# Hybrid linear-attention layer with routed experts and a gated embedding

A Trainium2 kernel in raw Bass, and a series of changes to it. Each change is traced through the code, then its result is given.

The kernel mixes prompt and sample tokens with gated linear attention and HGRN heads, then runs a top-4 routed expert layer, a per-layer embedding gate and a final norm. Each engine has its own instruction stream, and every cross-engine order comes from a counted semaphore. The sync engine streams each expert's weights as 12 units through `ring`, refilling a unit once `u_used` shows the PE has read it. The PE works in the eight banks of `ps`, the scalar and vector engines empty those banks, and `rows_added` counts the vector engine's adds of combined expert pairs into `hT`. Experts with more than `SLOTS` rows are finished by `overflow_blocks`, after which the last expert pair is combined and the gate matmuls run.

## The inputs

The reference program's inputs, by name, type and shape:

~~~text
x_prompt: float32 [1, 256, 1024]
x_sample: float32 [8, 4, 1024]
p_prompt: float32 [1, 1, 256, 256]
p_sample: float32 [1, 8, 4, 256]
state_gla: float32 [1, 8, 4, 64, 128]
state_hgrn: float32 [1, 8, 4, 128, 128]
g_mix: float32 [1, 1024]
w_in: float32 [1, 1024, 3600]
w_gk2: float32 [1, 16, 256]
b_gk2: float32 [1, 256]
gn_gla: float32 [1, 128]
lb_logits: float32 [2, 512]
gn_hgrn: float32 [1, 128]
w_out: float32 [1, 1024, 1024]
g_ffn: float32 [1, 1024]
w_router: float32 [1, 1024, 32]
b_router: float32 [1, 32]
w_gu: float32 [1, 32, 1024, 2048]
b_gu: float32 [1, 32, 2048]
w_dn: float32 [1, 32, 1024, 1024]
b_dn: float32 [1, 32, 1024]
g_ple: float32 [1, 1024]
w_ple_gate: float32 [1, 1024, 1024]
w_ple_proj: float32 [1, 256, 1024]
g_final: float32 [1024]
~~~

## The kernel

This version passes the check below. Parts that the changes do not touch are left out, as marked.

~~~python
from contextlib import ExitStack
import concourse.bass as bass
from concourse import mybir
F32 = mybir.dt.float32
I32 = mybir.dt.int32
U32 = mybir.dt.uint32
ALU = mybir.AluOpType
ACT = mybir.ActivationFunctionType
AX_X = mybir.AxisListType.X
P = 128
BANK = 512
EPS = 1e-6
SLOTS = 64
SWIGLU_LIMIT = 7.0
SWIGLU_ALPHA = 1.702
GLA_NORMALIZER = 16.0
CHUNK = 64
class Links:
    def __init__(self, eng, sem, base=0):
        self.eng, self.sem, self.base, self.n = eng, sem, base, 0
    def add(self, ins):
        self.n += 1
        ins.then_inc(self.sem, 1)
    def wait(self):
        self.eng.wait_ge(self.sem, self.base + self.n)
def build(nc, io, out):
    D = io["x_prompt"].shape[2]
    L = io["x_prompt"].shape[1]
    SB, SL = io["x_sample"].shape[:2]
    S = SB * SL
    T = L + S
    E = io["w_router"].shape[2]
    FF = io["w_dn"].shape[2]
    PLE = io["w_ple_proj"].shape[1]
    GH, GK, GV = io["state_gla"].shape[2:]
    HH, HK, HV = io["state_hgrn"].shape[2:]
    RANK = io["w_gk2"].shape[1]
    KD = D // P
    KF = FF // P
    TT = L // P
    NT = TT + 1
    NCH = L // CHUNK
    PAIRS = GH * GK // P
    HEADS = GH + HH
    KU = PAIRS + HH
    TOPK = 4
    BLOCKS = -(-T // SLOTS)
# ... lines 48 to 50 left out
    G = 4
# ... lines 52 to 60 left out
    NG = len(group_cols)
    Z_Q1, Z_K1, Z_Q2, Z_F2, Z_V, Z_I2, Z_G1, Z_G2 = 0, 2, 4, 8, 12, 16, 20, 24
    NZ = NG * G
    WSLOTS = 4
    UNITS = KD + KF // 2
    UCOLS = 2 * FF
    assert 2 * FF == 2 * D
    with ExitStack() as ctx:
        def sb(name, shape, dt=F32):
            return ctx.enter_context(nc.sbuf_tensor(name, shape, dt))
        def sem(name):
            return ctx.enter_context(nc.semaphore(name))
        ring = sb("ring", [P, UNITS * UCOLS])
        at = [0]
        def carve(*dims):
            n = 1
            for d in dims:
                n *= d
            v = ring[:, at[0]:at[0] + n]
            at[0] += n
            if len(dims) == 1:
                return v
            names = "abcd"[:len(dims)]
            return v.rearrange("p (" + " ".join(names) + ") -> p " + " ".join(names),
                               **{k: d for k, d in zip(names, dims)})
# ... lines 86 to 122 left out
        QUAD = 4
# ... lines 124 to 155 left out
        NV = 4 * KD + PAIRS + 2 * HH + 2
        vec_rows = sb("vec_rows", [NV, P])
        vecT = sb("vecT", [P, NV])
        V_MIX, V_FFN, V_PLE, V_FIN, V_BGK = 0, KD, 2 * KD, 3 * KD, 4 * KD
        V_LB = V_BGK + PAIRS
        V_GN = V_LB + 2 * HH
# ... lines 162 to 189 left out
        ps = ctx.enter_context(nc.psum_tensor("ps", [P, 8, BANK], F32))
# ... lines 191 to 297 left out
        cb_done = sem("cb_done")
        rows_added = sem("rows_added")
        ov_sel = sem("ov_sel")
        ov_xs_done = sem("ov_xs_done")
        ov_xs_copied = sem("ov_xs_copied")
# ... lines 303 to 315 left out
        ov_cb_done = sem("ov_cb_done")
        ov_added = sem("ov_added")
        pg_loaded = sem("pg_loaded")
        pg_done = sem("pg_done")
        pg_sig = sem("pg_sig")
        out_copied = [sem(f"out_copied{t}") for t in range(NT)]
        out_stored = sem("out_stored")
        block = ctx.enter_context(nc.Block())
        LOOP_G = 5
        LATE = LOOP_G * G
        LATE_HEADS = (0, 2, 3, 5)
        SQ_LAST = 1 + KD + KD // 2
        SUM_BANK = (7, 0, 5, 5)
        CB_BANK = (6, 7, 4, 5)
        LAST_BANK = (0, 6, 2, 4)
        XG_BANK = (2, 3, 6, 7)
        PAIRS_E = E // 2
        CB_ALL = (PAIRS_E - 1) * (KD // 2)
        U_ALL = E * UNITS
        def unit_src(e, c):
            if c < KD:
                return io["w_gu"][0, e, c * P:(c + 1) * P, :]
            c = 2 * (c - KD)
            return io["w_dn"][0, e, c * P:(c + 2) * P, :].rearrange("(c p) n -> p c n", p=P)
        def unit_dst(c):
            v = ring[:, c * UCOLS:(c + 1) * UCOLS]
            return v if c < KD else v.rearrange("p (c n) -> p c n", c=2)
        def most_rows(eng):
            eng.wait_ge(cnt_ready, 1)
            return eng.value_load(cnt_i[0:1, E:E + 1], min_val=0, max_val=T)
        def overflow_blocks(eng, most, body, after=None):
            n = eng.alloc_register(f"blocks_{eng.engine.name}")
            eng.reg_mov(n, 0)
            with eng.If(most > SLOTS):
                with eng.Fori(0, E) as e:
                    c = eng.value_load(cnt_i[0:1, bass.ds(e, 1)], min_val=0, max_val=T)
                    with eng.Fori(1, BLOCKS) as j:
                        with eng.If(c > j * SLOTS):
                            body(eng.snap(n, min_val=0, max_val=E * BLOCKS), e, j)
                            eng.reg_add(n, n, 1)
                if after:
                    after(eng.snap(n, min_val=1, max_val=E * BLOCKS))
        @block.sync
        def _(sp):
            cols = [(io["w_in"], c0 + j * P) for c0 in group_cols for j in range(G)]
            cols += [(io["w_out"], j * P) for j in range(KD)]
            def load_cols(i):
                w, c0 = cols[i]
                if i >= WSLOTS:
                    last = i - WSLOTS
                    if last < NZ:
                        sp.wait_ge(z_done, last + 1)
                    else:
                        sp.wait_ge(h_done, last - NZ + 1)
                sp.dma_start(wst[:, i % WSLOTS], w[0, :, c0:c0 + P].rearrange("(c p) n -> p c n", p=P)) \
                    .then_inc(w_loaded[i % WSLOTS], 16)
            def state_dram(gla, hgrn, u):
                if u < PAIRS:
                    return gla[0][:, 2 * u:2 * u + 2].rearrange("b h k v -> (h k) b v")
                return hgrn[0][:, u - PAIRS].rearrange("b k v -> k b v")
            def load_state(u):
                sp.dma_start(states[u], state_dram(io["state_gla"], io["state_hgrn"], u)).then_inc(state_loaded[u], 16)
# ... lines 378 to 402 left out
            sp.wait_ge(s0_stored, 16 * KU)
            for c in range(UNITS):
                if c < KD - WSLOTS:
                    load_cols(NZ + WSLOTS + c)
                sp.dma_start(unit_dst(c), unit_src(0, c)).then_inc(u_loaded[c], 16)
            for e in range(1, E):
                for c in range(UNITS):
                    sp.wait_ge(u_used, (e - 1) * UNITS + c + 1)
                    sp.dma_start(unit_dst(c), unit_src(e, c)).then_inc(u_loaded[c], 16)
            most = most_rows(sp)
            def load_block(n, e, j):
                sp.wait_ge(u_used, U_ALL)
                sp.wait_ge(ov_sel, n * 2 + 1)
                for c in range(UNITS):
                    sp.dma_start(unit_dst(c), unit_src(e, c)).then_inc(u_loaded[c], 16)
            def reload_last(n):
                sp.wait_ge(ov_added, n * KD)
                sp.dma_start(unit_dst(UNITS - 1), unit_src(E - 1, UNITS - 1)).then_inc(u_loaded[UNITS - 1], 16)
            overflow_blocks(sp, most, load_block, reload_last)
            for c in range(KD // 2):
                sp.wait_ge(u_used, U_ALL - UNITS + c + 1)
                sp.dma_start(ring[:, c * UCOLS:(c + 1) * UCOLS].rearrange("p (c n) -> p c n", c=2),
                             io["w_ple_gate"][0, 2 * c * P:(2 * c + 2) * P, :].rearrange("(c p) n -> p c n", p=P)) \
                    .then_inc(pg_loaded, 16)
            for t in range(TT):
                sp.wait_ge(out_copied[t], 1)
                sp.dma_start(out[0][0, t * P:(t + 1) * P, :], tok[:, t, :]).then_inc(out_stored, 16)
            sp.wait_ge(out_copied[TT], 2)
            sp.dma_start(out[1].rearrange("b l d -> (b l) d"), tok[0:S, TT, :]).then_inc(out_stored, 16)
            sp.wait_ge(out_stored, 16 * NT)
        @block.gpsimd
        def _(pool):
            lk = Links(pool, pool_link)
            lk.add(pool.memset(ident[:], 0.0))
            lk.add(pool.memset(ones[:], 1.0))
            lk.add(pool.memset(reset[:], 1.0))
            lk.add(pool.memset(maskf, 1.0))
            lk.add(pool.memset(seqmask[:], 1.0))
            lk.add(pool.memset(eps[:], EPS))
            lk.add(pool.memset(bgu[:], 0.0))
            lk.add(pool.iota(iota_i, pattern=[[1, BLOCKS * SLOTS]], base=1, channel_multiplier=0))
            lk.wait()
            pool.affine_select(out=ident[:], in_=ident[:], compare_op=ALU.not_equal, fill=1.0, base=0,
                               pattern=[[-1, P]], channel_multiplier=1).then_inc(consts_ready, 1)
            pool.dma_start(bgu[0:E, :], io["b_gu"][0]).then_inc(bgu_loaded, 16)
            pool.affine_select(out=upper[:], in_=ones[:], compare_op=ALU.is_gt, fill=0.0, base=0,
                               pattern=[[1, P]], channel_multiplier=-1).then_inc(consts_ready, 1)
            pool.memset(reset[:, 0:L].rearrange("p (n c) -> p n c", c=CHUNK)[:, :, 0:1], 0.0).then_inc(consts_ready, 1)
            pool.memset(reset[:, L:T].rearrange("p (n c) -> p n c", c=SL)[:, :, 0:1], 0.0).then_inc(consts_ready, 1)
            lk.add(pool.affine_select(out=maskf, in_=maskf, compare_op=ALU.is_ge, fill=0.0, base=0,
                                      pattern=[[1, P + 32]], channel_multiplier=-1))
            lk.wait()
            lk.add(pool.memset(maskf[0:CHUNK, CHUNK:P], 0.0))
            lk.add(pool.affine_select(out=maskf[0:32, P:P + 32], in_=ones[0:32, 0:32], compare_op=ALU.is_ge, fill=0.0,
                                      base=0, pattern=[[1, 32]], channel_multiplier=-1))
            lk.wait()
            lk.add(pool.affine_select(out=maskf[0:32, P:P + 32], in_=maskf[0:32, P:P + 32], compare_op=ALU.is_ge,
                                      fill=0.0, base=0, pattern=[[-SL, 32 // SL], [0, SL]], channel_multiplier=1))
            lk.add(pool.affine_select(out=seqmask[:], in_=seqmask[:], compare_op=ALU.is_ge, fill=0.0, base=0,
                                      pattern=[[-SL, SB]], channel_multiplier=1))
            lk.wait()
            pool.affine_select(out=seqmask[:], in_=seqmask[:], compare_op=ALU.is_ge, fill=0.0, base=SL - 1,
                               pattern=[[SL, SB]], channel_multiplier=-1).then_inc(consts_ready, 1)
            pool.wait_ge(consts_ready, 5)
            for j in range(4):
                pool.dma_start(smask[j * S:(j + 1) * S, :], seqmask[:]).then_inc(smask_loaded, 16)
            pool.tensor_copy(maski[:], maskf).then_inc(consts_ready, 1)
            pool.tensor_copy(iota1[:], iota_i).then_inc(consts_ready, 1)
            pool.memset(qr_pad, 0.0).then_inc(consts_ready, 1)
            pool.memset(qb_pad, 0.0).then_inc(consts_ready, 1)
            pool.memset(idx8[:], 0).then_inc(consts_ready, 1)
            pool.memset(top8[:], 0.0).then_inc(consts_ready, 1)
            pool.memset(rankp[:], 0.0).then_inc(rows_zeroed, 1)
            pool.memset(vmask[:], 0.0).then_inc(rows_zeroed, 1)
            pool.wait_ge(rows_zeroed, 2)
            pool.wait_ge(qk_ready, 1)
            pool.memset(att, 0.0).then_inc(att_zeroed, 1)
            pool.memset(kend_tok, 0.0).then_inc(att_zeroed, 1)
            for h in range(HEADS):
                if h == 0:
                    pool.wait_ge(v_copied, NT)
                if h >= 2:
                    pool.wait_ge(su_done, h - 1)
                pool.tensor_tensor(vmask[0:S, h % 2], tok[0:S, TT, h * P:(h + 1) * P].unsqueeze(1).to_broadcast([S, SB, P]),
                                   seqmask[0:S, :].unsqueeze(2).to_broadcast([S, SB, P]), ALU.mult).then_inc(vm_ready, 1)
            pool.wait_ge(ss_ready, 2)
            pool.memset(tok[32:64, TT, :], 0.0).then_inc(tok_zeroed, 1)
            pool.wait_ge(tok_zeroed, 1)
            pool.memset(tok[64:P, TT, :], 0.0).then_inc(tok_zeroed, 1)
        @block.scalar
        def _(act):
# ... lines 494 to 497 left out
            for name, n in (("g_mix", KD), ("g_ffn", KD), ("g_ple", KD), ("g_final", KD), ("b_gk2", PAIRS),
                            ("lb_logits", 2 * HH), ("gn_gla", 1), ("gn_hgrn", 1)):
                a = io[name]
                src = a.rearrange("(r p) -> r p", p=P) if len(a.shape) == 1 else a.rearrange("a (r p) -> (a r) p", p=P)
                act.dma_start(vec_rows[row:row + n, :], src).then_inc(vec_loaded, 16)
                row += n
            act.dma_start(r1w[:], io["w_in"][0, :, c_r1:c_r1 + RANK].rearrange("(c p) n -> p c n", p=P)).then_inc(r1w_loaded, 16)
# ... lines 505 to 508 left out
            act.dma_start(p_tok[0:S, TT, :], io["p_sample"][0].rearrange("b l d -> (b l) d")).then_inc(ple_loaded, 16)
            act.dma_start(w_pp[:], io["w_ple_proj"][0].rearrange("(c p) n -> p c n", p=P)).then_inc(ple_loaded, 16)
            for c in range(0, KD, 2):
                act.wait_ge(xT_done, c + 1)
                act.copy(hT[:, c, :], ps[:, c, 0:T]).then_inc(xT_copied_a, 1)
            def inv_rms(k):
                act.wait_ge(ss_ready, k + 1)
                to, src = (slice(0, E), slice(E, 2 * E)) if k == 1 else (slice(0, P), slice(0, P))
                lk.add(act.activation(lnbuf[to], ps[src, SUM_BANK[k], 0:T], ACT.Ln, bias=eps[src, 0:1], scale=1.0 / D))
                lk.wait()
                act.activation(rinv[to], lnbuf[to], ACT.Exp, scale=-0.5).then_inc(rinv_ready, 1)
# ... lines 520 to 532 left out
            def copy_groups(g0, g1):
                with act.Fori(g0, g1) as g:
                    for j in range(G):
                        act.wait_ge(z_done, g * G + (j + 1))
                        act.copy(z[:, bass.ds(g * G + j, 1), :], ps[:, j:j + 1, 0:T]).then_inc(z_copied, 1)
# ... lines 538 to 555 left out
            def copy_late(i, bank):
                act.wait_ge(z_done, LATE + i + 1)
                act.copy(z[:, LATE + i, :], ps[:, bank, 0:T]).then_inc(z_copied, 1)
# ... lines 559 to 563 left out
            def heads_rinv(i):
                act.wait_ge(oss_ready, 4 * (i + 1))
                a = osq[:, 4 * i:4 * (i + 1), :]
                lk.add(act.activation(a, ps[:, 0:4, 0:T], ACT.Ln, bias=eps[:, 0:1], scale=1.0 / P))
                lk.wait()
                act.activation(a, a, ACT.Exp, scale=-0.5).then_inc(orinv_ready, 1)
# ... lines 570 to 597 left out
            def copy_gathered(g, j):
                act.wait_ge(xg_done, QUAD * g + j + 1)
                bank = XG_BANK[j] if g == 0 else 2
                act.copy(xsT[g % 2][:, 2 * j:2 * j + 2].rearrange("p c x s -> p (c x s)"), ps[:, bank, :]).then_inc(xs_copied, 1)
            def copy_rows(e):
                act.wait_ge(u_used, (e + 1) * UNITS)
                to = y2[e // 2 % 2][(e % 2) * SLOTS:(e % 2 + 1) * SLOTS]
                for half in range(2):
                    act.copy(to[:, half * BANK:(half + 1) * BANK], ps[half * SLOTS:(half + 1) * SLOTS, 5, :]).then_inc(yr_copied, 1)
# ... lines 607 to 625 left out
            def extra_block(n, e, j):
# ... lines 627 to 637 left out
                act.copy(yrow, ps[:, 5, :]).then_inc(ov_y_copied, 1)
                act.wait_ge(ov_added, n * KD + KD)
            overflow_blocks(act, most, extra_block)
            for c in range(KD // 2):
                act.wait_ge(rows_added, CB_ALL + c + 1)
                act.activation(squares[:, 2 * c:2 * c + 2, :], hT[:, 2 * c:2 * c + 2, :], ACT.Square).then_inc(sq_ready, 1)
            inv_rms(2)
# ... lines 645 to 661 left out
        def _(pe):
            def mm(o, lhsT, rhs, start, stop):
                return pe.matmul(o, lhsT, rhs, start=start, stop=stop, skip_group_check=True)
            pe.wait_ge(consts_ready, 2)
            pe.wait_ge(x_loaded, 32)
            for c in range(KD):
                for t, (t0, n) in enumerate(tiles):
                    ins = pe.transpose(ps[:, c, t0:t0 + n], tok[0:n, t, c * P:(c + 1) * P], ident[0:n, 0:n])
                ins.then_inc(xT_done, 1)
            pe.wait_ge(vec_loaded, 16 * 8)
            pe.wait_ge(xT_copied_v, 1)
            pe.transpose(ps[:, 1, 0:NV], vec_rows[:], ident[0:NV, 0:NV]).then_inc(vec_done, 1)
            def project_chunk(j, a):
                for c in range(KD):
                    if a is acc and j == 0:
                        pe.wait_ge(xg0_ready, c + 1)
                    ins = mm(ps[:, j, 0:T], wst[:, j, c, :], a[:, c, :], c == 0, c == KD - 1)
                ins.then_inc(z_done, 1)
# ... lines 680 to 712 left out
            def project_late(i, bank):
                pe.wait_ge(w_loaded[i % G], 16 * (LOOP_G + i // G + 1))
                for c in range(KD):
                    ins = mm(ps[:, bank, 0:T], wst[:, i % G, c, :], aT[:, c, :], c == 0, c == KD - 1)
                ins.then_inc(z_done, 1)
# ... lines 718 to 760 left out
            def unit(h):
                return h // 2 if h < GH else h - GH + PAIRS
            def q_decayed(h):
                return qb_pad[:, unit(h), h % 2, :] if h < GH else e_b[:, unit(h), :]
# ... lines 765 to 774 left out
            def head_sums(h):
                pe.wait_ge(osq_ready, h + 1)
                if h == 0:
                    pe.wait_ge(smp_ready, 2)
                if h == 4:
                    pe.wait_ge(orinv_ready, 1)
                mm(ps[:, h % 4, 0:T], ones[:], osq[:, h, :], True, True).then_inc(oss_ready, 1)
            pe.wait_ge(s_ready, 1)
            for h in range(HEADS):
# ... lines 784 to 792 left out
                if h % 4 == 0:
                    pe.wait_ge(smp_ready, h // 4 + 1)
                mm(ps[:, b, L:T], smp[:, h // 4, :], ident[:, (h % 4) * S:(h % 4 + 1) * S], False, True).then_inc(o_done, 1)
                pe.wait_ge(vm_ready, h + 1)
                if h:
# ... lines 798 to 810 left out
            def stream_chunk(c):
                pe.wait_ge(sq_ready, 1 + c + 1)
                pe.wait_ge(xg_ready, c + 1)
                ins = mm(ps[E:2 * E, SUM_BANK[1], 0:T], ones[:, 0:E], squares[:, c, :], c == 0, c == KD - 1)
                if c == KD - 1:
                    ins.then_inc(ss_ready, 1)
                ins = mm(ps[0:E, 1, 0:T], w_rt[:, c, :], aT[:, c, :], c == 0, c == KD - 1)
                if c == KD - 1:
                    ins.then_inc(lg_done, 1)
            def project_out(c, h0, h1):
                for h in range(h0, h1):
                    ins = mm(ps[:, 4 + c % 4, 0:T], wst[:, (NZ + c) % WSLOTS, h, :], acc[:, h, :], h == 0, h == HEADS - 1)
                return ins
# ... lines 824 to 851 left out
            def rinv_columns(bank):
                for t, (t0, n) in enumerate(tiles):
                    ins = pe.transpose(ps[0:n, bank, t * P:t * P + E], rinv[0:E, t0:t0 + n], ident[0:E, 0:E])
                ins.then_inc(rc_done, 1)
            rinv_columns(1)
            pe.wait_ge(memb_ready, 1)
            pe.wait_ge(rc_copied, 2)
            for t, (t0, n) in enumerate(tiles):
# ... lines 860 to 865 left out
            ins.then_inc(rank_done, 1)
            pe.wait_ge(gate_done, 1)
            for t, (t0, n) in enumerate(tiles):
                ins = pe.transpose(ps[0:E, 0, t0:t0 + n], gate_e[0:n, t, :], ident[0:n, 0:n])
# ... lines 870 to 876 left out
            def halves(bank, lhsT, rhs0, rhs1, start, stop):
                mm(ps[0:SLOTS, bank, :], lhsT, rhs0, start, stop)
                return mm(ps[SLOTS:P, bank, :], lhsT, rhs1, start, stop)
            def gather_chunk(g, c):
                j = c // 2
                if c % 2 == 0:
                    if g:
                        pe.wait_ge(xs_copied, QUAD * g + j)
                    if j == 0:
                        pe.wait_ge(sel_ready, g + 1)
# ... lines 887 to 893 left out
            def combine(p, c, bank):
                ins = mm(ps[:, bank, 0:T], y2[p % 2][:, c * P:(c + 1) * P], selT[:], True, p > 0)
                if p == 0:
                    ins = mm(ps[:, bank, 0:T], b_dn[:, c * P:(c + 1) * P], gateT, False, True)
                return ins
            def combine_half(p, half):
                pe.wait_ge(yr_copied, 4 * p + 4)
                pe.wait_ge(st_copied, p + 1)
                if 4 * p + 2 * half:
                    pe.wait_ge(rows_added, 4 * p + 2 * half)
                if half:
                    pe.wait_ge(yr_copied, 4 * p + 6)
                for i in (2, 3, 0, 1):
                    ins = combine(p, 4 * half + i, CB_BANK[i])
                    if i % 2:
                        ins.then_inc(cb_done, 1)
            def bias(e):
                pe.wait_ge(ehot_ready, e + 1)
                for b in range(2):
                    halves(b, ehot[:], bgu[:, b * FF:b * FF + BANK], bgu[:, b * FF + BANK:(b + 1) * FF], True, False)
            def gate_up(e, c):
                pe.wait_ge(u_loaded[c], 16 * e + 16)
                if e % QUAD == 0 and c % 2 == 0:
                    pe.wait_ge(xs_copied, e + c // 2 + 1)
                for b in range(2):
                    w0 = c * UCOLS + b * FF
                    ins = halves(b, xsT[e // QUAD % 2][:, c, e % QUAD, :], ring[:, w0:w0 + BANK], ring[:, w0 + BANK:w0 + FF],
                                 False, c == KD - 1)
                ins.then_inc(u_used, 1)
            for c in range(4):
                gather_chunk(0, c)
            for e in range(E):
# ... lines 926 to 932 left out
                if e >= 2:
                    combine_half(e // 2 - 1, e % 2)
                if g + 1 < E // QUAD:
                    gather_chunk(g + 1, 2 * j)
                pe.wait_ge(hid_ready, e + 1)
# ... lines 938 to 941 left out
                ins.then_inc(hT_done, 1)
                if g + 1 < E // QUAD:
                    gather_chunk(g + 1, 2 * j + 1)
                pe.wait_ge(hT_copied, e + 1)
                if e:
                    pe.wait_ge(yr_copied, 2 * e)
                if e >= 2:
                    pe.wait_ge(rows_added, 2 * (e - 2) + 1)
                for c in range(KF // 2):
                    pe.wait_ge(u_loaded[KD + c], 16 * e + 16)
                    for k in range(2):
                        kc = 2 * c + k
                        x0 = (kc % (KF // 2)) * P + (kc // (KF // 2)) * SLOTS
                        w0 = (KD + c) * UCOLS + k * D
                        ins = halves(5, hidT[:, x0:x0 + SLOTS], ring[:, w0:w0 + BANK], ring[:, w0 + BANK:w0 + D],
                                     kc == 0, kc == KF - 1)
                    ins.then_inc(u_used, 1)
                    if c == 1 and e % 2 == 1:
                        pe.wait_ge(selg_ready, g + 1)
                        for t, (t0, m) in enumerate(tiles):
                            ins = pe.transpose(ps[:, 3, t0:t0 + m], selg[0:m, t, j - 1:j + 1, :].rearrange("p a s -> p (a s)"),
                                               ident[0:m, 0:m])
                        ins.then_inc(st_done, 1)
                    if c == 2 and e < KD:
                        if e:
                            pe.wait_ge(pp_copied, e)
                        for k in range(PLE // P):
                            ins = mm(ps[:, 4, 0:T], w_pp[:, k, e * P:(e + 1) * P], pT[:, k, :], k == 0, k == PLE // P - 1)
                        ins.then_inc(pp_done, 1)
                if e < KD:
                    pe.wait_ge(pp_copied, e + 1)
            most = most_rows(pe)
            def extra_block(n, e, j):
                pe.wait_ge(yr_copied, 2 * E)
                pe.wait_ge(st_copied, PAIRS_E)
                pe.wait_ge(rows_added, CB_ALL)
                pe.wait_ge(ov_sel, n * 2 + 1)
                for t, (t0, m) in enumerate(tiles):
                    ins = halves(2, sel[0:m, t, 0, :], tok[0:m, t, 0:D // 2], tok[0:m, t, D // 2:D], t == 0, t == NT - 1)
                ins.then_inc(ov_xs_done, 1)
# ... lines 982 to 988 left out
                for c in range(KD):
                    x0 = (c % (KD // 2)) * P + (c // (KD // 2)) * SLOTS
                    pe.wait_ge(u_loaded[c], n * 16 + (16 * E + 16))
                    for b in range(2):
                        w0 = c * UCOLS + b * FF
# ... lines 994 to 999 left out
                pe.wait_ge(ov_hT_copied, n + 1)
                pe.wait_ge(ov_sel, n * 2 + 2)
                for t, (t0, m) in enumerate(tiles):
                    ins = pe.transpose(ps[:, 4, t0:t0 + m], selg[0:m, t, 0:2, :].rearrange("p a s -> p (a s)"), ident[0:m, 0:m])
                ins.then_inc(ov_st_done, 1)
                for c in range(KF // 2):
                    pe.wait_ge(u_loaded[KD + c], n * 16 + (16 * E + 16))
                    for k in range(2):
                        kc = 2 * c + k
# ... lines 1009 to 1015 left out
                for c in range(KD):
                    if c:
                        pe.wait_ge(ov_added, n * KD + c)
                    r = slice((c // (KD // 2)) * SLOTS, (c // (KD // 2) + 1) * SLOTS)
                    x0 = (c % (KD // 2)) * P
                    mm(ps[:, 6, 0:T], yrow[r, x0:x0 + P], selT1[r, :], True, True).then_inc(ov_cb_done, 1)
                pe.wait_ge(ov_added, n * KD + KD)
            overflow_blocks(pe, most, extra_block)
            pe.wait_ge(yr_copied, 2 * E)
            pe.wait_ge(st_copied, PAIRS_E)
            pe.wait_ge(rows_added, CB_ALL)
            for c in range(KD):
                ins = combine(PAIRS_E - 1, c, LAST_BANK[c // 2] + c % 2)
                if c % 2:
                    ins.then_inc(cb_done, 1)
            def final_chunk(c):
                if c == 0:
                    pe.wait_ge(rinv_ready, 3)
                pe.wait_ge(sq_ready, SQ_LAST + c + 1)
                ins = mm(ps[:, SUM_BANK[3], 0:T], ones[:], squares[:, c, :], c == 0, c == KD - 1)
                if c == KD - 1:
                    ins.then_inc(ss_ready, 1)
                pe.wait_ge(fin_ready, c + 1)
                for t, (t0, n) in enumerate(tiles):
                    if t < TT or c < KD // 2:
                        b = (6, 2, 4)[t] + c // 4
                        pe.transpose(ps[0:n, b, (c % 4) * P:(c % 4 + 1) * P], fin[:, c, t0:t0 + n], ident[:])
            pe.wait_ge(pg_loaded, 16 * (KD // 2))
            pe.wait_ge(rows_added, CB_ALL + 1)
            for c in range(KD):
                if c >= 2:
                    pe.wait_ge(pg_scaled, c - 1)
                for i in range(KD):
                    k = i
                    if c == 0:
                        pe.wait_ge(xg_ready, KD + i + 1)
                    ins = mm(ps[:, c % 2, 0:T], ring[:, k * D + c * P:k * D + (c + 1) * P], aT[:, k, :], i == 0, i == KD - 1)
                ins.then_inc(pg_done, 1)
                if c == 0:
                    pe.wait_ge(sq_ready, SQ_LAST)
                    for k in range(KD):
                        ins = mm(ps[:, SUM_BANK[2], 0:T], ones[:], squares[:, k, :], k == 0, k == KD - 1)
                    ins.then_inc(ss_ready, 1)
                if c >= 2:
# ... lines 1060 to 1068 left out
        def _(dve):
# ... lines 1070 to 1076 left out
            for c in range(KD):
                if c % 2 == 0:
                    dve.wait_ge(xT_copied_a, c // 2 + 1)
                else:
                    dve.wait_ge(xT_copied_v, c // 2 + 1)
                dve.tensor_scalar(acc[:, c, :], hT[:, c, :], vecT[:, V_MIX + c:V_MIX + c + 1], None, ALU.mult).then_inc(xg0_ready, 1)
            l0, l1 = vecT[:, V_LB:V_LB + HH], vecT[:, V_LB + HH:V_LB + 2 * HH]
            lk.add(dve.tensor_tensor(lbt[:, 0], l0, l1, ALU.max))
# ... lines 1085 to 1126 left out
            def by_chunk(a):
                return ((a[:, :, 0:L].rearrange("p u (n c) -> p u n c", c=CHUNK), NCH, CHUNK),
                        (a[:, :, L:T].rearrange("p u (n c) -> p u n c", c=SL), SB, SL))
# ... lines 1130 to 1154 left out
            dve.wait_ge(pT_done, 1)
            dve.tensor_copy(pT[:], ps[:, 6:8, 0:T]).then_inc(pT_copied, 1)
            dve.wait_ge(att_zeroed, 2)
            for t, (t0, n) in enumerate(tiles):
# ... lines 1159 to 1201 left out
            for i in range(2):
# ... lines 1203 to 1206 left out
                lk.wait()
                dve.tensor_reduce(smp[:, i, :], smp_tmp.rearrange("p b v -> p v b"), AX_X, ALU.add).then_inc(smp_ready, 1)
                dve.wait_ge(smp_ready, i + 1)
            def sample_state(h):
                u = h // 2 if h < GH else h - GH + PAIRS
                st = states[u]
                if h >= GH or h % 2 == 0:
                    lk.add(dve.tensor_tensor(st, st, dec[:, u, NCH:NCH + SB].unsqueeze(2).to_broadcast([P, SB, P]), ALU.mult))
                    lk.wait()
                r = slice((h % 2) * GK, (h % 2 + 1) * GK) if h < GH else slice(0, P)
                dve.wait_ge(su_done, h + 1)
                src = ps[r, 6:8, :].rearrange("p b (s v) -> p (b s) v", v=P)
                dve.tensor_tensor(st[r], st[r], src, ALU.add).then_inc(su_used, 1)
            def head_norm(h):
                dve.wait_ge(orinv_ready, h // 4 + 1)
                gn = vecT[:, V_GN + (h >= GH):V_GN + (h >= GH) + 1]
                lk.add(dve.scalar_tensor_tensor(o_raw[:, h, :], o_raw[:, h, :], gn, osq[:, h, :], ALU.mult, ALU.mult))
                lk.wait()
                dve.tensor_tensor(acc[:, h, :], o_raw[:, h, :], z[:, Z_G1 + h, :], ALU.mult).then_inc(o_ready, 1)
# ... lines 1226 to 1239 left out
            for c in range(KD):
                dve.wait_ge(h_done, c + 1)
                dve.tensor_tensor(hT[:, c, :], hT[:, c, :], ps[:, 4 + c % 4, 0:T], ALU.add).then_inc(h_ready, 1)
                dve.wait_ge(h_ready, c + 1)
                dve.tensor_scalar(aT[:, c, :], hT[:, c, :], vecT[:, V_FFN + c:V_FFN + c + 1], None, ALU.mult).then_inc(xg_ready, 1)
            dve.wait_ge(lg_done, 1)
            dve.wait_ge(rinv_ready, 2)
# ... lines 1247 to 1250 left out
                lk.add(dve.tensor_tensor(logit[0:n, t, :], ps[0:n, 0, t * E:(t + 1) * E], b_rt[0:n, :], ALU.add))
            lk.wait()
            for t, (t0, n) in enumerate(tiles):
                lk.add(dve.max(top8[0:n, t, :], logit[0:n, t, :]))
            lk.wait()
            for t, (t0, n) in enumerate(tiles):
                lk.add(dve.max_index(idx8[0:n, t, :], top8[0:n, t, :], logit[0:n, t, :]))
            dve.tensor_tensor(pk[:], top8[:, :, 0:TOPK], top8[:, :, 0:1].to_broadcast([P, NT, TOPK]), ALU.subtract) \
                .then_inc(pk_ready, 1)
            lk.wait()
            lk.add(dve.tensor_scalar(idxf[:], idx8[:, :, 0:TOPK], 1.0, None, ALU.add))
            lk.wait()
            lk.add(dve.tensor_tensor(onehot.rearrange("p t k e -> p (t k) e"),
                                     iota1[:, 0:E].unsqueeze(1).to_broadcast([P, NT * TOPK, E]),
                                     idxf[:].rearrange("p t k -> p (t k)").unsqueeze(2).to_broadcast([P, NT * TOPK, E]), ALU.is_equal))
            lk.wait()
            dve.tensor_reduce(memb[:], onehot.rearrange("p t k e -> p t e k"), AX_X, ALU.add).then_inc(memb_ready, 1)
            dve.wait_ge(pk_exp, 1)
            lk.add(dve.tensor_reduce(psum_k[:, :, 0:1], pk[:], AX_X, ALU.add))
            lk.wait()
            lk.add(dve.reciprocal(psum_k[:, :, 1:2], psum_k[:, :, 0:1]))
            lk.wait()
            lk.add(dve.tensor_tensor(pk[:], pk[:], psum_k[:, :, 1:2].to_broadcast([P, NT, TOPK]), ALU.mult))
            lk.wait()
            lk.add(dve.tensor_tensor(gated.rearrange("p t k e -> p (t k) e"), onehot.rearrange("p t k e -> p (t k) e"),
                                     pk[:].rearrange("p t k -> p (t k)").unsqueeze(2).to_broadcast([P, NT * TOPK, E]), ALU.mult))
            lk.wait()
            dve.tensor_reduce(gate_e[:], gated.rearrange("p t k e -> p t e k"), AX_X, ALU.add).then_inc(gate_done, 1)
            dve.wait_ge(rank_done, 1)
            for t, (t0, n) in enumerate(tiles):
                lk.add(dve.scalar_tensor_tensor(rankp[0:n, t, :], ps[0:n, 1, t * E:(t + 1) * E], 1.0, memb[0:n, t, :],
                                                ALU.add, ALU.mult))
            lk.add(dve.tensor_copy(cnt_f[:, 0:E], ps[0:1, 1, NT * E:(NT + 1) * E]))
            lk.wait()
            lk.add(dve.tensor_reduce(cnt_f[:, E:E + 1], cnt_f[:, 0:E], AX_X, ALU.max))
            lk.wait()
            dve.tensor_copy(cnt_i[:], cnt_f[:]).then_inc(cnt_ready, 1)
            def select(g):
                dve.tensor_tensor(sel[:], iota1[:, 0:SLOTS].unsqueeze(1).unsqueeze(1).to_broadcast([P, NT, QUAD, SLOTS]),
                                  rankp[:, :, g * QUAD:(g + 1) * QUAD].unsqueeze(3).to_broadcast([P, NT, QUAD, SLOTS]),
                                  ALU.is_equal).then_inc(sel_ready, 1)
            def hot(e):
                dve.tensor_copy(ehot[:], ident[:, e:e + 1].to_broadcast([P, SLOTS])).then_inc(ehot_ready, 1)
            def add_half(p, half):
                k = 4 * p + 2 * half
                if k:
                    dve.wait_ge(rows_added, k)
                dve.wait_ge(cb_done, k + 1)
                a = hT[:, 4 * half + 2:4 * half + 4, :]
                dve.tensor_tensor(a, a, ps[:, CB_BANK[2]:CB_BANK[2] + 2, 0:T], ALU.add).then_inc(rows_added, 1)
                dve.wait_ge(cb_done, k + 2)
                a = hT[:, 4 * half:4 * half + 2, :]
                dve.tensor_tensor(a, a, ps[:, CB_BANK[0]:CB_BANK[0] + 2, 0:T], ALU.add).then_inc(rows_added, 1)
            lk.wait()
            dve.wait_ge(rows_zeroed, 1)
            select(0)
            hot(0)
            for e in range(E):
                if e % QUAD == 0:
                    g = e // QUAD
                    if g:
                        dve.wait_ge(st_done, 2 * g)
                    dve.wait_ge(sel_ready, g + 1)
                    dve.wait_ge(gate_done, 1)
                    dve.tensor_tensor(selg[:], sel[:], gate_e[:, :, e:e + QUAD].unsqueeze(3).to_broadcast([P, NT, QUAD, SLOTS]),
                                      ALU.mult).then_inc(selg_ready, 1)
                    if e + QUAD < E:
                        dve.wait_ge(selg_ready, g + 1)
                        dve.wait_ge(xg_done, QUAD * (g + 1))
                        select(g + 1)
                dve.wait_ge(u_used, e * UNITS + KD)
                dve.tensor_scalar(gbuf, ps[:, 0, :], SWIGLU_LIMIT, None, ALU.min).then_inc(gate_ready, 1)
                dve.tensor_scalar(ubuf, ps[:, 1, :], -SWIGLU_LIMIT, SWIGLU_LIMIT, ALU.max, ALU.min).then_inc(up_ready, 1)
                dve.wait_ge(up_ready, 2 * e + 1)
# ... lines 1325 to 1331 left out
                if e >= 2:
                    add_half(e // 2 - 1, e % 2)
            most = most_rows(dve)
            def extra_block(n, e, j):
                dve.wait_ge(selg_ready, E // QUAD)
                dve.wait_ge(hid_ready, E)
                dve.wait_ge(rows_added, CB_ALL)
                dve.wait_ge(st_done, PAIRS_E)
                slot = iota1[:, bass.ds(j * SLOTS, SLOTS)]
                dve.tensor_tensor(sel[:, :, 0, :], slot.unsqueeze(1).to_broadcast([P, NT, SLOTS]),
                                  rankp[:, :, bass.ds(e, 1)].to_broadcast([P, NT, SLOTS]), ALU.is_equal).then_inc(ov_chain, 1)
                dve.wait_ge(ov_chain, n * 4 + 1)
                dve.tensor_copy(ehot[:], ident[:, bass.ds(e, 1)].to_broadcast([P, SLOTS])).then_inc(ov_sel, 1)
                for a, b, m in ((0, TT, P), (TT, NT, S)):
                    ins = dve.tensor_tensor(selg[0:m, a:b, 0:2, :], sel[0:m, a:b, 0, :].unsqueeze(2).to_broadcast([m, b - a, 2, SLOTS]),
                                            gate_e[0:m, a:b, bass.ds(e, 1)].unsqueeze(2).to_broadcast([m, b - a, 2, SLOTS]),
                                            ALU.mult)
                ins.then_inc(ov_sel, 1)
                dve.wait_ge(ov_gu_done, n + 1)
                dve.tensor_scalar(gbuf, ps[:, 0, :], SWIGLU_LIMIT, None, ALU.min).then_inc(ov_gate, 1)
                dve.tensor_scalar(ubuf, ps[:, 1, :], -SWIGLU_LIMIT, SWIGLU_LIMIT, ALU.max, ALU.min).then_inc(ov_chain, 1)
                dve.wait_ge(ov_chain, n * 4 + 2)
# ... lines 1354 to 1357 left out
                for c in range(KD):
                    dve.wait_ge(ov_cb_done, n * KD + (c + 1))
                    dve.tensor_tensor(hT[:, c, :], hT[:, c, :], ps[:, 6, 0:T], ALU.add).then_inc(ov_added, 1)
                dve.wait_ge(ov_added, n * KD + KD)
                dve.wait_ge(ov_sel, n * 2 + 2)
                dve.nop().then_inc(ov_chain, 1)
                dve.wait_ge(ov_chain, n * 4 + 4)
            overflow_blocks(dve, most, extra_block)
            for m in range(KD // 2):
                dve.wait_ge(cb_done, CB_ALL + m + 1)
                a = hT[:, 2 * m:2 * m + 2, :]
                b = LAST_BANK[m]
                dve.tensor_tensor(a, a, ps[:, b:b + 2, 0:T], ALU.add).then_inc(rows_added, 1)
                dve.wait_ge(rows_added, CB_ALL + m + 1)
                for k in (2 * m, 2 * m + 1):
                    dve.tensor_scalar(aT[:, k, :], hT[:, k, :], vecT[:, V_PLE + k:V_PLE + k + 1], None, ALU.mult) \
                        .then_inc(xg_ready, 1)
            def finish(c):
                dve.wait_ge(pg_sig, c + 1)
                lk.add(dve.tensor_tensor(pgt[:, c % 2], pgt[:, c % 2], acc[:, c, :], ALU.mult))
                lk.wait()
                dve.tensor_tensor(hT[:, c, :], hT[:, c, :], pgt[:, c % 2], ALU.add).then_inc(h3_ready, 1)
                dve.wait_ge(h3_ready, c + 1)
                dve.tensor_scalar(fin[:, c, :], hT[:, c, :], vecT[:, V_FIN + c:V_FIN + c + 1], None, ALU.mult) \
                    .then_inc(fin_ready, 1)
# ... lines 1383 to 1390 left out
            dve.tensor_scalar(tok[:, 1, :], ps[:, 2:4, :].rearrange("p b n -> p (b n)"), rcol[:, 1:2], None, ALU.mult) \
                .then_inc(out_copied[1], 1)
            dve.tensor_scalar(tok[0:S, TT, BANK:D], ps[0:S, 0, :], rcol[0:S, TT:NT], None, ALU.mult).then_inc(out_copied[TT], 1)
_INS = ["x_prompt", "x_sample", "p_prompt", "p_sample", "state_gla", "state_hgrn", "g_mix", "w_in", "w_gk2", "b_gk2",
        "gn_gla", "lb_logits", "gn_hgrn", "w_out", "g_ffn", "w_router", "b_router", "w_gu", "b_gu", "w_dn", "b_dn",
        "g_ple", "w_ple_gate", "w_ple_proj", "g_final"]
def kernel(**inputs):
# ... lines 1398 to 1402 left out
    for name in _INS:
        a = np.ascontiguousarray(inputs[name])
        arrays[f"in_{name}"] = a
        io[name] = nc.dram_tensor(f"in_{name}", a.shape, mybir.dt.from_np(a.dtype), kind="ExternalInput").ap()
# ... lines 1407 to 1409 left out
    out = [nc.dram_tensor(f"out_{i}", tuple(s), F32, kind="ExternalOutput").ap() for i, s in enumerate(shapes)]
# ... lines 1411 to 1414 left out
~~~

## The check

Each version is built for the chip and then run in the instruction-level simulator with its race detector on. The run must end, and the outputs must be finite and agree with the reference within bounds. A version can fail by a data race (a PSUM bank conflict among them), a semaphore race, a deadlock, NaN or inf, wrong values, a read of memory that it has not written, or a refusal by the build. The simulator fills memory that was never written with NaN and refuses most reads of bytes that still belong to an earlier tile.

## Change 1, to the kernel above

~~~diff
--- before.py
+++ after.py
@@ -343,7 +343,7 @@
         def most_rows(eng):
             eng.wait_ge(cnt_ready, 1)
             return eng.value_load(cnt_i[0:1, E:E + 1], min_val=0, max_val=T)
-        def overflow_blocks(eng, most, body, after=None):
+        def overflow_blocks(eng, most, body):
             n = eng.alloc_register(f"blocks_{eng.engine.name}")
             eng.reg_mov(n, 0)
             with eng.If(most > SLOTS):
@@ -353,8 +353,6 @@
                         with eng.If(c > j * SLOTS):
                             body(eng.snap(n, min_val=0, max_val=E * BLOCKS), e, j)
                             eng.reg_add(n, n, 1)
-                if after:
-                    after(eng.snap(n, min_val=1, max_val=E * BLOCKS))
         @block.sync
         def _(sp):
             cols = [(io["w_in"], c0 + j * P) for c0 in group_cols for j in range(G)]
@@ -412,13 +410,10 @@
             most = most_rows(sp)
             def load_block(n, e, j):
                 sp.wait_ge(u_used, U_ALL)
-                sp.wait_ge(ov_sel, n * 2 + 1)
                 for c in range(UNITS):
                     sp.dma_start(unit_dst(c), unit_src(e, c)).then_inc(u_loaded[c], 16)
-            def reload_last(n):
-                sp.wait_ge(ov_added, n * KD)
-                sp.dma_start(unit_dst(UNITS - 1), unit_src(E - 1, UNITS - 1)).then_inc(u_loaded[UNITS - 1], 16)
-            overflow_blocks(sp, most, load_block, reload_last)
+                sp.wait_ge(ov_added, n * KD + KD)
+            overflow_blocks(sp, most, load_block)
             for c in range(KD // 2):
                 sp.wait_ge(u_used, U_ALL - UNITS + c + 1)
                 sp.dma_start(ring[:, c * UCOLS:(c + 1) * UCOLS].rearrange("p (c n) -> p c n", c=2),
@@ -1041,7 +1036,6 @@
                         b = (6, 2, 4)[t] + c // 4
                         pe.transpose(ps[0:n, b, (c % 4) * P:(c % 4 + 1) * P], fin[:, c, t0:t0 + n], ident[:])
             pe.wait_ge(pg_loaded, 16 * (KD // 2))
-            pe.wait_ge(rows_added, CB_ALL + 1)
             for c in range(KD):
                 if c >= 2:
                     pe.wait_ge(pg_scaled, c - 1)
~~~

The change drops `reload_last` and its hook, replaces the `ov_sel` wait in `load_block` with an `ov_added` wait after the loads, and removes the PE's `rows_added` wait before the gate matmuls. Two things are to be checked: whether `ring` is overwritten only after its readers finish, and whether `xg_ready` holds the gate matmuls until banks 0 and 1 have been read.

Before a block's loads the sync engine still waits for `u_used` to reach `U_ALL`, which the PE posts with the last weight matmul of its expert loop. PE matmuls complete in program order, so block 0 overwrites a `ring` with no reader left. After issuing block `n` it waits for `ov_added` to reach `n * KD + KD`. The vector engine adds 8 counts per block, each behind an `ov_cb_done` that the PE posts after that block's weight matmuls. Block `n + 1` and the `w_ple_gate` loads thus follow the last read of block `n`. The PE gets its `u_loaded` counts from DMAs issued before the wait, so no circle forms. The gate matmuls read columns 0 to 8191, units 0 to 3 of 12, so unit 11 need not be restored.

With `LAST_BANK` at `(0, 6, 2, 4)`, the `m == 0` add reads banks 0 and 1. `dve.wait_ge(rows_added, CB_ALL + m + 1)` stands between it and the ninth `xg_ready` count. The first gate matmul waits for 9, and bank 1 is written later in the same stream, so both banks have been read.

Verdict: it passes the check.

Result: the version passed the check.

## Change 2, on top of change 1

~~~diff
--- before.py
+++ after.py
@@ -327,7 +327,7 @@
         SQ_LAST = 1 + KD + KD // 2
         SUM_BANK = (7, 0, 5, 5)
         CB_BANK = (6, 7, 4, 5)
-        LAST_BANK = (0, 6, 2, 4)
+        LAST_BANK = (6, 2, 0, 4)
         XG_BANK = (2, 3, 6, 7)
         PAIRS_E = E // 2
         CB_ALL = (PAIRS_E - 1) * (KD // 2)
~~~

The change reorders `LAST_BANK`, so the first final combine pair uses banks 6 and 7, the second 2 and 3, and the third 0 and 1. Two things are to be checked: whether banks 6 and 7 are free when the first pair is written, and whether the vector engine has added banks 0 and 1 into `hT` before the gate matmuls write them.

In the expert loop banks 6 and 7 were last filled for `add_half`, whose second add reads `CB_BANK[0]:CB_BANK[0] + 2`. Over `e` from 2 to `E - 1` those adds give `rows_added` 2 * (E - 2) counts, which equals `CB_ALL`, and the final count is a read of banks 6 and 7. The PE waits for `CB_ALL` before the last combine, and an overflow block ends by waiting for its own adds from bank 6. The first pair finds its banks free.

Banks 0 and 1 now hold chunks 4 and 5, which the vector engine adds at `m == 2`. In the version it starts from, the PE has only the `pg_loaded` wait, which counts DMAs, and the `xg_ready` wait before the gate matmuls. At `c == 0` and `i == 0` it asks for `KD + i + 1`, which is 9.

Counts 9 and 10 follow the `m == 0` add, which reads banks 6 and 7, while the `m == 2` add precedes counts 13 and 14. The first gate matmul therefore writes bank 0 with `start` set while the vector engine's read of chunk 4 is unordered against it. The PE and vector engine collide in bank 0.

Verdict: it fails with a data race.

Result: the version failed with a data race.

~~~text
PsumBankConflict: PSUM bank conflict (core 0): PE WRITE(ps) and the earlier DVE READ(ps) both use PSUM bank 0, partitions 0-31, and nothing orders them: the earlier instruction is DVE instruction #450 and engine PE is only synchronized with DVE instructions through #445. Two engines may not access one 2048-byte PSUM bank within the same 32-partition quadrant at the same time, reads included and whether or not their bytes overlap (here partitions 0-127 on DVE and 0-127 on PE): the bank is one single-ported RAM per partition and the hardware does not arbitrate. On trn2 the NEFF runs to completion and NRT reports TRAINIUM_NC_ERROR_TYPE_PSUM_COLLISION (NRT_EXEC_COMPLETED_WITH_ERR, code 1004), a colliding read can return corrupted data and a colliding Activation or DVE write is mostly dropped; measured for every pairing of a PE write, an Activation read or write and a DVE read or write in one block, clean across quadrants and across banks. Order the two with a semaphore wait, or put them on different banks. (neuron-cc's scheduler fences such pairs, in a pass concourse does not run; Tile serializes the accesses to each PSUM bank.)
[cut]
~~~

## Change 3, to the kernel above

~~~diff
--- before.py
+++ after.py
@@ -1041,7 +1041,6 @@
                         b = (6, 2, 4)[t] + c // 4
                         pe.transpose(ps[0:n, b, (c % 4) * P:(c % 4 + 1) * P], fin[:, c, t0:t0 + n], ident[:])
             pe.wait_ge(pg_loaded, 16 * (KD // 2))
-            pe.wait_ge(rows_added, CB_ALL + 1)
             for c in range(KD):
                 if c >= 2:
                     pe.wait_ge(pg_scaled, c - 1)
~~~

The change removes the PE's wait for `rows_added` to reach `CB_ALL + 1` before the gate matmuls. Two things are to be checked: whether the `xg_ready` wait at `c == 0` puts the first write of bank 0 after the add that reads banks 0 and 1, and whether the writes of bank 1 at `c == 1` are ordered after that same add.

The last combine puts chunks 0 and 1 into banks 0 and 1, since `LAST_BANK[0]` is 0. At `m == 0` the vector engine adds `ps[:, b:b + 2, 0:T]` into `hT`, raising `rows_added` to `CB_ALL + 1`, and then executes `dve.wait_ge(rows_added, CB_ALL + m + 1)`. Only behind that wait does this loop write `aT` for chunks 0 and 1, each with one `xg_ready` count. The 8 earlier counts came from the loop that follows `h_done`, so these two are the ninth and tenth. At `c == 0` and `i == 0` the PE waits for `KD + i + 1`, which is 9, before its first matmul into `ps[:, c % 2, 0:T]`. That write of bank 0 is after the completed add.

At `c == 1` there is no `xg_ready` wait, but the PE reaches this trip only after the `c == 0` loop, whose last `xg_ready` wait asked for 16. Sixteen counts need all four adds of the last loop finished. The writes of bank 1 are therefore behind the same read of banks 0 and 1, and the removed wait demanded nothing beyond it.

Verdict: it passes the check.

Result: the version passed the check.
